# A change to a kernel

A Trainium2 kernel in raw Bass. Each change is traced through the code before it is run; then its result is given, and at the end why.

## The inputs

From the reference program:

~~~python
D_MODEL = 1024
BATCH = 1
SEQ = 512
DEPTH = 1
DEC_BATCH = 8
DEC_SEQ = 8
PAST_LEN = 1024
PAGE_SIZE = 128
POOL_WIDTH = D_MODEL // 2
POOL_WINDOWS = (2, 4, 8, 16)
POOL_GROUPS = len(POOL_WINDOWS)
POOL_GROUP_WIDTH = POOL_WIDTH // POOL_GROUPS
POOL_STATE = max(POOL_WINDOWS) - 1
HEAD_DIM = 64
N_HEADS = (D_MODEL - POOL_WIDTH) // HEAD_DIM
N_KV = 2
REP = N_HEADS // N_KV
NSA_WIDTH = N_HEADS * HEAD_DIM
KV_WIDTH = N_KV * HEAD_DIM
L_CMP = 32
STRIDE = 16
L_SEL = 64
TOP_N = 16
WINDOW = 512
N_BUCKETS = 32
MAX_DIST = 128
D_FF = ((8 * D_MODEL // 3 + 127) // 128) * 128
IN_WIDTH = POOL_WIDTH + NSA_WIDTH + 6 * KV_WIDTH + 3 * N_HEADS
ALPHA = (2.0 * DEPTH) ** 0.25
BETA = (8.0 * DEPTH) ** -0.25
Q_BLOCK = 64
LN_EPS = 1e-5
NEG = -1e30
kernel_name = "hymba_pool_nsa_macaron_decode_step"
~~~

The reference program's inputs, by name, type and shape:

~~~text
x_prompt: float32 [1, 512, 1024]
x_sample: float32 [8, 8, 1024]
c_prompt: float32 [1, 1024]
c_sample: float32 [8, 1024]
cache_k_cmp: float32 [1, 80, 128, 2, 64]
cache_v_cmp: float32 [1, 80, 128, 2, 64]
cache_k_slc: float32 [1, 80, 128, 2, 64]
cache_v_slc: float32 [1, 80, 128, 2, 64]
page_table: int32 [8, 8]
state_k_win: float32 [1, 8, 512, 2, 64]
state_v_win: float32 [1, 8, 512, 2, 64]
state_pool: float32 [1, 8, 15, 512]
w_ada: float32 [1, 1024, 9216]
b_ada: float32 [1, 9216]
ln_gain: float32 [1, 3, 1024]
ln_bias: float32 [1, 3, 1024]
w_ffn1_in: float32 [1, 1024, 5632]
w_ffn1_out: float32 [1, 2816, 1024]
w_ffn2_in: float32 [1, 1024, 5632]
w_ffn2_out: float32 [1, 2816, 1024]
w_in: float32 [1, 1024, 1816]
w_phi_k1: float32 [1, 2048, 64]
w_phi_k2: float32 [1, 64, 64]
w_phi_v1: float32 [1, 2048, 64]
w_phi_v2: float32 [1, 64, 64]
cmp_pos: float32 [1, 32, 64]
w_pool: float32 [1, 4, 128, 128]
pool_scale: float32 [1, 512]
w_out: float32 [1, 1024, 1024]
rel_bias: float32 [8, 32]
~~~

## The kernel

This version passes the check below. Parts that the changes do not touch are left out, as marked.

~~~python
from contextlib import ExitStack
import numpy as np
import concourse.bass as bass
from concourse import mybir
F32 = mybir.dt.float32
F32R = mybir.dt.float32r
I32 = mybir.dt.int32
ALU = mybir.AluOpType
ACT = mybir.ActivationFunctionType
AX = mybir.AxisListType
P = 128
D = 1024
KT = D // P
TP = 512
NB = 8
NI = 8
TS = NB * NI
T = TP + TS
# ... lines 19 to 21 left out
FT = FF // P
NH, NG, REP, DH = 8, 2, 4, 64
PAST, PAGE = 1024, 128
NPG = PAST // PAGE
WIN = 512
LC, STR = 32, 16
CP = (TP - LC) // STR + 1
CS = (PAST - LC) // STR + 1
# ... lines 30 to 32 left out
PST = 15
# ... lines 34 to 39 left out
EOFF = 128
BTW = EOFF + PAST + NI
# ... lines 42 to 66 left out
def build(nc, x_prompt, x_sample, c_prompt, c_sample, cache_k_cmp, cache_v_cmp, cache_k_slc, cache_v_slc,
# ... lines 68 to 72 left out
    ds = bass.ds
    with ExitStack() as ctx:
        def sb(name, shape, dt=F32, where=ctx):
            return where.enter_context(nc.sbuf_tensor(name, shape, dt))
        def sem(name):
            return ctx.enter_context(nc.semaphore(name))
        XT = sb("XT", [P, KT, T])
        RAW = sb("RAW", [P, 2, WCH])
# ... lines 81 to 86 left out
        IDN = sb("IDN", [P, P])
        ONE = sb("ONE", [P, P])
        IX = sb("IX", [1, NB * NPG], I32)
        T2 = sb("T2", [P, 2, T])
# ... lines 91 to 94 left out
        MU = sb("MU", [P, T])
# ... lines 96 to 102 left out
        AR2N, AR1N = 2 * KT * T, 2 * FT * T
        AR2 = sb("AR2", [P, AR2N])
        AR1 = sb("AR1", [P, AR1N])
        def carve(ar, size, sizes):
            at, out = 0, {}
            for name, n in sizes:
                out[name] = ar[:, at:at + n]
                at += n
            assert at <= size, (at, size)
            return out
# ... lines 113 to 115 left out
        ps = ctx.enter_context(nc.psum_tensor("ps", [P, 8, 512], F32))
        BTD = nc.dram_tensor("bt_dram", [NH, BTW], F32, kind="Internal").ap()
# ... lines 118 to 163 left out
        def load_chunk(sp, n, slot, parts, inc_before):
            sp.wait_ge(split_done, n + 1)
            for dst, src in parts:
                sp.dma_start(dst, src).then_inc(raw_full[slot], 16)
# ... lines 168 to 177 left out
        def hi(act, n, slot, full):
            act.wait_ge(raw_full[slot], full)
            act.wait_ge(chunk_mm, n + 1)
            nc.scalar.activation(WH[:, slot, :], RAW[:, slot, :], ACT.Copy).then_inc(hi_done, 1)
# ... lines 182 to 202 left out
        def split_args(ph, j, it=None, per=0):
# ... lines 204 to 231 left out
        def mod_hi(act, m, i):
            act.wait_ge(u32_ready, KT * i + m + 1)
            nc.scalar.activation(UH[:, m, :], T2[:, m % 2, :], ACT.Copy).then_inc(uh_done, 1)
# ... lines 235 to 248 left out
        def ln_dve(dve, i, mod):
# ... lines 250 to 257 left out
            dve.sem_inc(var_ready, 1)
# ... lines 259 to 269 left out
        def ln_act(act, i, mod):
            for m in range(KT):
                act.wait_ge(centered, KT * i + m + 1)
                act.wait_ge(sq_used, KT * i + m + 1)
                nc.scalar.activation(T2[:, m % 2, :], XT[:, m, :], ACT.Square).then_inc(sq_ready, 1)
# ... lines 275 to 284 left out
        def residual(dve, m, s, gate, count):
            dve.wait_ge(chunk_mm, count)
# ... lines 287 to 341 left out
        def in_act(act, i, a, it, j, nxt):
# ... lines 343 to 347 left out
            else:
                act.wait_ge(slot_free[1], SL0[a][1] + 2 + it * 2 + j // 2)
                nc.scalar.activation(HH[:, ds(f, 1), :], T2[:, 0, :].unsqueeze(1), ACT.Copy).then_inc(hh_done, 1)
        def in_dve(dve, i, a, it, j, nxt):
            lo(dve, *nxt)
            f = it * 2 + j // 2
            if j % 2 == 1:
# ... lines 355 to 357 left out
                nc.vector.tensor_tensor(tok2(T2[:, 0, :]), tok2(MU[:, :]), psv(1), ALU.mult).then_inc(slot_free[1], 1)
                dve.wait_ge(hh_done, FT * (i - 1) + 1 + f)
                nc.vector.tensor_tensor(HL[:, ds(f, 1), :], T2[:, 0, :].unsqueeze(1),
                                        HH[:, ds(f, 1), :].bitcast(F32), ALU.subtract).then_inc(hl_done, 1)
        def ffn_dve(dve, i):
# ... lines 363 to 388 left out
            dve.sem_inc(sum_ready, 1)
# ... lines 390 to 416 left out
        def ada_load(sp, q, slot):
            sp.wait_ge(ada_mm, q + 1)
            sp.dma_start(AW[:, slot, :].rearrange("p (k n) -> p k n", k=KT),
                         wav[:, :, ds(q * P, P)]).then_inc(ada_full[slot], 16)
        def ada_pe(pe, bank, t, slot, before):
            half = (before // 2)
            pe.wait_ge(ada_full[slot], 16 * (half + 1) + 8 * (t - slot))
            for k in range(KT):
                mm = nc.tensor.matmul(ps[:, bank, ds(t * NC, NC)], AW[:, slot, k * P:(k + 1) * P], CT[:, k, :],
                                      start=(k == 0), stop=(k == KT - 1))
            mm.then_inc(ada_mm, 1)
        def ada_evac(dst, bank, n):
            nc.vector.tensor_tensor(ADA[:, dst:dst + n, :],
                                    ps[:, bank, 0:n * NC].rearrange("p (t c) -> p t c", c=NC),
                                    PV[:, dst:dst + n].unsqueeze(2).to_broadcast([P, n, NC]), ALU.add)
# ... lines 432 to 437 left out
                nc.vector.tensor_scalar(ADA[:, GATE[q]:GATE[q] + 8, :], ADA[:, GATE[q]:GATE[q] + 8, :], 0.5, None, ALU.mult)
            nc.vector.drain()
        v1 = carve(AR1, AR1N, [("QT", 15 * T), ("NAT", 5 * 768), ("VCN", NB * P), ("KCS", 512), ("KCP", 32), ("VCP", P),
                               ("GN", 96), ("GR", 16), ("QB", 512), ("WPL", 512), ("PX", 1584),
# ... lines 442 to 448 stand in the diff
        nat_a, nat_d = sem("nat_a"), sem("nat_d")
        kv_out = sem("kv_out")
        def win_parts(slot, c0, c1):
            wv = w_in[0].rearrange("(k p) n -> p k n", p=P)
            dst = RAW[:, slot, :].rearrange("p (k n) -> p k n", k=KT)
            return [(dst[:, :, 0:64], wv[:, :, c0]), (dst[:, :, 64:128], wv[:, :, c1])]
        NATG = []
        for t in range(5):
            NATG.append((t, (MKC, MVC, MKS, MVS), NAT[:, t, 0:512]))
            NATG.append((t, (MKW, MVW), NAT[:, t, 512:768]))
        for k, t in enumerate((3, 4)):
            NATG.append((t, (0, 1, 2, 3), NATP[:, k, :]))
        def attn_sp(sp):
            a = "w_in"
            n0 = CH0[a]
            with sp.Fori(0, 2) as it:
                for j in range(2):
                    c = (it * 2 + j) * P
                    load_chunk(sp, it * 2 + (n0 + j), (n0 + j) % 2, win_parts((n0 + j) % 2, ds(c, 64), ds(c + 64, 64)), None)
# ... lines 468 to 472 left out
            with sp.Fori(0, 3) as it:
                for j in range(2):
                    c = (it * 2 + j) * P + 1024
                    load_chunk(sp, it * 2 + (n0 + 8 + j), (n0 + j) % 2, win_parts((n0 + j) % 2, ds(c, 64), ds(c + 64, 64)), None)
            wv = w_in[0].rearrange("(k p) n -> p k n", p=P)
            slot = n0 % 2
            dst = RAW[:, slot, :].rearrange("p (k n) -> p k n", k=KT)
            load_chunk(sp, n0 + 14, slot, [(dst[:, :, 12 * q:12 * q + 12], wv[:, :, 1792 + 12 * q:1804 + 12 * q])
# ... lines 481 to 483 left out
            def out_load(q, j):
                slot = (n0 + j) % 2
                cols = ds((q + j) * P, P)
                dst = RAW[:, slot, :].rearrange("p (k n) -> p k n", k=KT)
                load_chunk(sp, q + (n0 + j), slot,
                           [(dst[:, 0:4, :], wo[0:512, cols].rearrange("(k p) n -> p k n", p=P))]
                           + [(dst[64 * g:64 * g + 64, 4:8, :],
                               wo[512 + 256 * g:768 + 256 * g, cols].rearrange("(r d) n -> d r n", d=DH)) for g in range(2)],
                           None)
# ... lines 493 to 524 stand in the diff
            with nc.allow_non_contiguous_dma(reason="a few gates"):
                for b in range(2):
                    for c in range(3):
                        sp.dma_start(GR[64 * b:64 * b + 64, :, c:c + 1],
                                     bass.AP(GD.tensor, c * NB * 64 + b * 64, [[1, 64], [128, 4], [1, 1]])).then_inc(gr_in, 16)
            sp.wait_ge(vc_ready, 1)
            with sp.Fori(0, 4) as it:
                sp.wait_ge(sk_t, it * 6 + 6)
                for b in range(2):
                    for j in range(NPG):
                        page = sp.value_load(IX[0:1, ds(it * 16 + (b * NPG + j), 1)], min_val=0, max_val=79)
                        sp.dma_start(KSN[:, b, j, :], cache_k_slc[0, ds(page, 1)].rearrange("a p g d -> (a p) (g d)")).then_inc(ksn_full, 16)
                    sp.dma_start(KWN[:, b], state_k_win[0, ds(it * 2 + b, 1)].rearrange("a (j p) g d -> p (a j) (g d)", p=P)).then_inc(kwn_full, 16)
                sp.wait_ge(o_t, 4)
                sp.wait_ge(sav_done, it + 1)
                for b in range(2):
                    sp.dma_start(VWN[:, b], state_v_win[0, ds(it * 2 + b, 1)].rearrange("a (j p) g d -> p (a j) (g d)", p=P)).then_inc(vwn_full, 16)
                    for j in range(NPG):
                        page = sp.value_load(IX[0:1, ds(it * 16 + (b * NPG + j), 1)], min_val=0, max_val=79)
                        sp.dma_start(VSN[:, b, j, :], cache_v_slc[0, ds(page, 1)].rearrange("a p g d -> (a p) (g d)")).then_inc(vsn_full, 16)
            with sp.Fori(1, 4) as it:
                for j in range(2):
# ... lines 547 to 553 stand in the diff
            nc.gpsimd.memset(VCP[:, :], 0.0).then_inc(phi_zero, 1)
            nc.gpsimd.memset(v1["QB"][:, :], 0.0)
            for c in range(3):
                pool.dma_start(GD[c].rearrange("b h i -> h b i"),
                               QT[NH * c:NH * c + NH, MG, TP:T].rearrange("h (b i) -> h b i", b=NB)).then_inc(gd_out, 16)
            pool.drain()
            for g in range(2):
                qb = nc.gpsimd.tensor_copy(QB[64 * g:64 * g + 64, :, 32 * g:32 * g + 32].rearrange("p b (r i) -> p r b i", r=4),
                                           QT[64 * g:64 * g + 64, 4:8, TP:T].rearrange("p r (b i) -> p r b i", b=NB))
            qb.then_inc(qb_ready, 1)
            for k, (dp, dsm) in enumerate(((p_kc, s_kc), (p_vc, s_vc), (p_ks, s_ks), (p_vs, s_vs), (p_kw, s_kw), (p_vw, s_vw))):
# ... lines 565 to 568 left out
                pool.dma_start(dp[0, 0].rearrange("(t p) g d -> p t (g d)", p=P), NAT[:, 0:4, c:c + P]).then_inc(kv_out, 16)
                row = dsm[0] if k < 4 else dsm[0, :, WIN - NI:WIN]
                pool.dma_start(row.rearrange("b t g d -> b t (g d)"), NAT[0:TS, 4, c:c + P]).then_inc(kv_out, 16)
            for dst, src in ((s_kw, state_k_win), (s_vw, state_v_win)):
                pool.dma_start(dst[0, :, 0:WIN - NI].rearrange("b t g d -> b (t g d)").rearrange("b (x y) -> b x y", y=1024),
                               src[0, :, NI:WIN].rearrange("b t g d -> b (t g d)").rearrange("b (x y) -> b x y", y=1024)).then_inc(kv_out, 16)
# ... lines 575 to 590 stand in the diff
                nc.gpsimd.tensor_copy(C_[:, :, 0:PST], EXS[:, g])
                nc.gpsimd.tensor_copy(C_[:, :, PST:PST + NI], QT[:, g, TP:T].rearrange("p (b t) -> p b t", b=NB))
                cur, nxt, cs_, ns_ = A_, B_, C_, D_
                s = 1
                while s < w:
# ... lines 596 to 604 left out
                nc.gpsimd.tensor_scalar(ns_[:, :, PST:23], cs_[:, :, PST:23], 1.0 / w, 0.0, ALU.mult, ALU.add)
                pool.drain()
                nc.gpsimd.tensor_tensor(QT[:, g, 0:TP], nxt[:, 16:528], QT[:, g, 0:TP], ALU.subtract)
                us = QT[:, g, TP:T].rearrange("p (b t) -> p b t", b=NB)
                nc.gpsimd.tensor_tensor(us, ns_[:, :, PST:23], us, ALU.subtract).then_inc(pooled, 1)
            pool.wait_ge(o_t, 4)
            pool.wait_ge(vnw_in, 32)
            with pool.Fori(0, 4) as it:
                pool.wait_ge(ss_mm, it + 1)
                nc.gpsimd.tensor_copy(QBS.rearrange("p (b n) -> p b n", b=2), QB[:, ds(it * 2, 2), :])
                nc.gpsimd.tensor_copy(KCSS[:, 0:2 * CS], KCS[:, ds(it * (2 * CS), 2 * CS)])
                nc.gpsimd.tensor_copy(KTS[:, :, PAST:PAST + NI], QT[:, MKS, ds(it * 16 + TP, 16)].rearrange("p (b i) -> p b i", b=2))
                nc.gpsimd.tensor_copy(KTW[:, :, WIN:WIN + NI],
                                      QT[:, MKW, ds(it * 16 + TP, 16)].rearrange("p (b i) -> p b i", b=2)).then_inc(sq_copy, 1)
# ... lines 619 to 629 stand in the diff
            with pe.Fori(0, 7) as it:
                for j in range(2):
                    pe.wait_ge(slot_free[j], SL0[a][j] + 1 + it)
                    product(pe, it * 2 + (CH0[a] + j), (CH0[a] + j) % 2, j, 0, KT, UH, UL, True, True)
            pe.wait_ge(slot_free[0], SL0[a][0] + 8)
            product(pe, CH0[a] + 14, CH0[a] % 2, 0, 0, KT, UH, UL, True, True)
            pe.wait_ge(win_done, 15)
            for k, (t, tiles, dst) in enumerate(NATG):
                n = P if t < 4 else TS
                if k >= 4:
                    pe.wait_ge((nat_a, nat_d)[k % 2], (k - 4) // 2 + 1)
                for q, m in enumerate(tiles):
                    mm = nc.tensor.transpose(ps[0:n, k % 4, q * P:(q + 1) * P], QT[:, m, t * P:t * P + n], IDN[:, :])
                mm.then_inc(nat_t, 1)
            pe.wait_ge(nat_a, NA_ALL)
            pe.wait_ge(nat_d, ND_ALL)
            for t in range(4):
# ... lines 647 to 665 stand in the diff
                nc.tensor.matmul(ps[0:CS, b // 4, (b % 4) * P:(b % 4 + 1) * P], HG[:, b * CS:(b + 1) * CS], W2V[:, :],
                                 start=True, stop=True)
            nc.tensor.matmul(ps[0:CP, 2, 0:P], HG[:, NB * CS:NB * CS + CP], W2V[:, :], start=True, stop=True).then_inc(cmp2, 1)
            pe.wait_ge(vc_ready, 1)
            for g in range(NG):
                for r in range(REP):
                    for t in range(4):
                        o = r * P + t * 32
                        mm = nc.tensor.matmul(ps[:, g, o:o + 32], QT[64 * g:64 * g + 64, 4 + r, t * P:(t + 1) * P],
                                              KCP[64 * g:64 * g + 64, 0:32], start=True, stop=True)
            mm.then_inc(cs_mm, 1)
            pe.wait_ge(cp_ready, 1)
            for h in range(NH):
                mm = nc.tensor.transpose(ps[:, 2 + h // 4, (h % 4) * P:(h % 4 + 1) * P],
                                         v1["PCX"][:, h * P:(h + 1) * P], IDN[:, :])
# ... lines 681 to 693 left out
            with pe.Fori(0, REP) as it:
                pe.wait_ge(qs_ready, it + 1)
                def scores(i):
# ... lines 697 to 699 left out
                    nc.tensor.matmul(ps[:, i % 4, 0:n], QS[64 * g:64 * g + 64, t * P:(t + 1) * P],
                                     QT[64 * g:64 * g + 64, (MKS, MKW)[br], 0:n], start=True, stop=True).then_inc(s_mm, 1)
# ... lines 702 to 745 left out
            with pe.Fori(0, 4) as it:
# ... lines 747 to 756 left out
                for k in range(6):
                    pe.wait_ge((sk_a, sk_d)[k % 2], it * 3 + (k // 2 + 1))
                    for j in range(4):
                        src = KSN[:, k // 2, 4 * (k % 2) + j, :] if k < 4 else KWN[:, k - 4, j, :]
# ... lines 761 to 764 left out
                nc.tensor.transpose(ps[:, 6, 0:P], SX[:, XC0:XC0 + P], IDN[:, :]).then_inc(sct, 1)
# ... lines 766 to 774 left out
                nc.tensor.matmul(ps[:, 6, 128:128 + NBLK], SPC[0:CS, :], COV[0:CS, :], start=True, stop=True).then_inc(im1, 1)
                pe.wait_ge(im_ready, it + 1)
                nc.tensor.matmul(ps[:, 6, 160:160 + NBLK], RSUM[:, :], IM[:, :], start=True, stop=True).then_inc(im2, 1)
                for k, (eng_sem, cnt, cols) in enumerate(((sp_win, 1, [XW0 + j * P for j in range(4)]),
# ... lines 779 to 812 left out
                nc.tensor.transpose(ps[:, 6, 256:384], OW[:, :], IDN[:, :]).then_inc(so_t, 1)
# ... lines 814 to 819 left out
        def attn_act(act):
            a = "w_in"
            def evac(m, s, scale, n):
                act.wait_ge(chunk_mm, n + 3)
                dst = QT[:, ds(m, 1), :].rearrange("p a (h t) -> p (a h) t", h=2)
                nc.scalar.activation(dst, psv(s), ACT.Copy, scale=scale).then_inc(slot_free[s], 1)
            for m0, its, scale in ((0, 2, 1.0), (4, 2, QSC), (8, 3, 1.0)):
                with act.Fori(0, its) as it:
# ... lines 828 to 833 left out
            nc.scalar.activation(tok2(QT[0:24, MG, :]), ps[0:24, 0:2, 0:HT], ACT.Sigmoid).then_inc(slot_free[0], 1)
            act.drain()
            act.sem_inc(win_done, 15)
            for k, (t, tiles, dst) in enumerate(NATG):
                if k % 2 == 0:
                    n = P if t < 4 else TS
                    act.wait_ge(nat_t, k + 1)
                    nc.scalar.activation(dst[0:n], ps[0:n, k % 4, 0:len(tiles) * P], ACT.Copy).then_inc(nat_a, 1)
# ... lines 842 to 860 stand in the diff
            act.wait_ge(phi_zero, 1)
            for t in range(4):
                cp = nc.scalar.activation(VCP[32 * t:32 * t + CP, :], ps[0:CP, 2, 0:P], ACT.Copy)
            cp.then_inc(vc_ready, 1)
# ... lines 865 to 871 stand in the diff
            nc.scalar.activation(PTC[:, 0:4, :].rearrange("p h n -> p (h n)"), ps[:, 2, :], ACT.Copy).then_inc(cpt_a, 1)
            with act.Fori(0, REP) as it:
                for i in range(16):
                    g, t, br = item(i)
                    n = (t + 1) * P
# ... lines 877 to 879 left out
                    if i % 2 == 1:
# ... lines 881 to 884 left out
                        nc.scalar.activation(PT[:, 0, 0:nk], ps[:, 4, 0:nk], ACT.Copy).then_inc(pt_a, 1)
            for r in range(2):
                act.wait_ge(o_t, r + 1)
                nc.scalar.activation(QT[:, 4 + r, 0:TP], ps[:, r, :], ACT.Copy).then_inc(o_a, 1)
# ... lines 889 to 893 left out
            with act.Fori(0, 4) as it:
                def keys(k):
                    act.wait_ge(sk_t, it * 6 + (k + 7))
                    dst = KTS[:, k // 2, 0:512] if k < 4 else KTW[:, 0, 0:512]
                    nc.scalar.activation(dst, ps[:, 4, :], ACT.Copy).then_inc(sk_a, 1)
# ... lines 899 to 907 left out
                nc.scalar.activation(SPC[0:CS, :], ps[0:CS, 6, 0:P], ACT.Copy).then_inc(spc_ev, 1)
# ... lines 909 to 912 left out
                nc.scalar.activation(SPT[:, 0:512], ps[:, 4, :], ACT.Copy).then_inc(sp_a, 1)
# ... lines 914 to 917 left out
                nc.scalar.activation(SPT[:, 1024:1536], ps[:, 4, :], ACT.Copy).then_inc(sp_a, 1)
                act.wait_ge(so_t, it + 1)
                for g in range(2):
                    so = nc.scalar.activation(QT[64 * g:64 * g + 64, 4:8, ds(it * 16 + TP, 16)].rearrange("p r (b i) -> p r b i", b=2),
                                              ps[0:64, 6, 256:384].rearrange("p (b g r i) -> p g r b i", b=2, g=2, r=4)[:, g],
                                              ACT.Copy)
# ... lines 924 to 927 left out
            act.wait_ge(kv_out, 16 * KV_STORES)
            for m in range(KT):
                nc.scalar.activation(UH[:, m, :], QT[:, m, :], ACT.Copy).then_inc(uh_done, 1)
            for j in range(8):
                hi(act, *split_args(*next_chunk("w_out", j)))
        def attn_dve(dve):
# ... lines 934 to 936 left out
                lo(dve, n, slot)
            for k, (t, tiles, dst) in enumerate(NATG):
                if k % 2 == 1:
                    n = P if t < 4 else TS
# ... lines 941 to 960 stand in the diff
            nc.vector.drain()
            nc.vector.tensor_reduce(NM8[:, :, :], PCX[:, :, :, :], AX.X, ALU.min)
            nc.vector.drain()
            nc.vector.tensor_tensor(PCX[:, :, :, :], NM8[:, :, :].unsqueeze(3).to_broadcast([P, NH, 4, 32]), PCX[:, :, :, :],
                                    ALU.subtract).then_inc(cx_ready, 1)
            dve.wait_ge(ct2_ready, 1)
            nc.vector.tensor_reduce(SUMC[:, :, :], PCX[:, :, :, :], AX.X, ALU.add)
            nc.vector.drain()
            nc.vector.reciprocal(WC[:, :, :], SUMC[:, :, :])
            nc.vector.scalar_tensor_tensor(out=v1["PCX"][:, :], in0=v1["CB"][:, :], scalar=BIG / 10, in1=v1["PCX"][:, :],
# ... lines 971 to 984 left out
            with dve.Fori(0, REP) as it:
                dve.wait_ge(s_mm, it * 16 + 1)
                nc.vector.tensor_copy(QS.unsqueeze(1), QT[:, ds(it + 4, 1), 0:TP]).then_inc(qs_ready, 1)
# ... lines 988 to 1001 left out
                def combine(g):
# ... lines 1003 to 1008 left out
                    nc.vector.tensor_tensor(TMPO, ps[:, 6 + g, :].rearrange("p (c t n) -> p c t n", c=2, t=4),
                                            WGT[:, g].unsqueeze(3).to_broadcast([P, 2, 4, DH]), ALU.mult).then_inc(comb[g], 1)
# ... lines 1011 to 1023 left out
            dve.sem_inc(on_done, 1)
            for r in range(2, 4):
                dve.wait_ge(o_t, r + 1)
                nc.vector.tensor_copy(QT[:, 4 + r, 0:TP], ps[:, r, :]).then_inc(o_d, 1)
# ... lines 1028 to 1034 left out
            with dve.Fori(0, 4) as it:
                def keys(k):
                    dve.wait_ge(sk_t, it * 6 + (k + 7))
                    dst = KTS[:, k // 2, 512:1024] if k < 4 else KTW[:, 1, 0:512]
                    nc.vector.tensor_copy(dst, ps[:, 5, :]).then_inc(sk_d, 1)
# ... lines 1040 to 1043 left out
                nc.vector.tensor_reduce(NMC, SX[:, XC0:XC0 + CS], AX.X, ALU.min).then_inc(scx, 1)
# ... lines 1045 to 1080 left out
                nc.vector.tensor_reduce(NMS, SX[:, 0:PAST + NI], AX.X, ALU.min).then_inc(sx_slc, 1)
# ... lines 1082 to 1090 left out
                for k in range(4):
                    rows, g = slice(32 * k, 32 * k + 32), k % 2
                    so = nc.vector.tensor_tensor(SO[rows], ps[rows, 7, 0:384].rearrange("p (c n) -> p c n", c=3)[:, :, g * DH:(g + 1) * DH],
                                                 WS[rows].unsqueeze(2).to_broadcast([32, 3, DH]), ALU.mult)
                so.then_inc(so_comb, 1)
                nc.vector.drain()
                nc.vector.tensor_tensor(OW[:, 0:DH], SO[:, 0], SO[:, 1], ALU.add)
                nc.vector.drain()
                nc.vector.tensor_tensor(OW[:, 0:DH], OW[:, 0:DH], SO[:, 2], ALU.add).then_inc(ow_ready, 1)
                nc.vector.drain()
            for m in range(KT):
                dve.wait_ge(uh_done, KT * 2 + m + 1)
                nc.vector.tensor_tensor(UL[:, m, :], QT[:, m, :], UH[:, m, :].bitcast(F32), ALU.subtract).then_inc(u_split, 1)
            nc.vector.memset(RS[:, :], 0.0)
            nc.vector.drain()
            for j in range(8):
                n, slot, _f = split_args(*next_chunk("w_out", j))
                lo(dve, n, slot)
# ... lines 1109 to 1120 stand in the diff
        KSN = v3["KSN"].rearrange("p (b j n) -> p b j n", b=2, j=NPG)
        KWN = v3["KWN"].rearrange("p (b j n) -> p b j n", b=2, j=4)
        VWN = v3["VWN"].rearrange("p (b j n) -> p b j n", b=2, j=4)
        KTS = v3["KTS"].rearrange("p (b t) -> p b t", b=2)
        KTW = v3["KTW"].rearrange("p (b t) -> p b t", b=2)
        base4 = PAST + NI + WIN + NI + 2 * PAST + 4 * WIN
        v4 = carve(AR2[:, base4:AR2N], AR2N - base4, [("X", 4 * 512), ("PT", 2 * 512)])
        X = v4["X"].rearrange("p (s n) -> p s n", s=4)
        PT = v4["PT"].rearrange("p (s n) -> p s n", s=2)
        QS = T2[:, 1, 0:512]
        VCN = v1["VCN"].rearrange("p (b n) -> p b n", b=NB)
        KCS, KCP, VCP = v1["KCS"], v1["KCP"], v1["VCP"]
        GN = v1["GN"].rearrange("p (c h t) -> p c h t", c=3, h=NH)
        GR = v1["GR"][:, 0:12].rearrange("p (a c) -> p a c", a=4)
        QB = v1["QB"].rearrange("p (b n) -> p b n", b=NB)
        WPL = v1["WPL"].rearrange("p (g n) -> p g n", g=4)
        PX = v1["PX"]
        G = v1["G"].rearrange("p (h n) -> p h n", h=NH)
        CB = v1["CB"].rearrange("p (h t c) -> p h t c", h=NH, t=4)
# ... lines 1140 to 1147 stand in the diff
        NMX = MU[:, 0:16]
        SUM = MU[:, 16:32].rearrange("p (g c t) -> p g c t", g=2, c=2)
        WGT = MU[:, 32:48].rearrange("p (g c t) -> p g c t", g=2, c=2)
        NM8 = MU[:, 48:80].rearrange("p (h t) -> p h t", h=NH)
        SUMC = MU[:, 80:112].rearrange("p (h t) -> p h t", h=NH)
        WC = MU[:, 112:144].rearrange("p (h t) -> p h t", h=NH)
        BV = MU[:, 144:146]
        TMPO = T2[:, 0, 0:512].rearrange("p (c t n) -> p c t n", c=2, t=4)
        GD = nc.dram_tensor("gate_dram", [3, NB, NH, NI], F32, kind="Internal").ap()
        phi_zero = sem("phi_zero")
        phi_full = sem("phi_full")
# ... lines 1159 to 1166 stand in the diff
        pconv = sem("pconv")
# ... lines 1168 to 1174 stand in the diff
        spn_in, spn_t, exs_ready = sem("spn_in"), sem("spn_t"), sem("exs_ready")
        pooled = sem("pooled")
        wpl_in = sem("wpl_in")
        pm_mm, pm_done = sem("pm_mm"), sem("pm_done")
        cs_mm, cx_ready, cp_ready, ct2_ready = sem("cs_mm"), sem("cx_ready"), sem("cp_ready"), sem("ct2_ready")
# ... lines 1180 to 1182 left out
        off5 = 15 * T + 5 * 768 + NB * P + 512 + 32 + P + 96 + 16 + 512 + 512 + 1584
        v5 = carve(AR1[:, off5:AR1N], 8192, [("SX", PAST + NI + WIN + NI + P), ("SPT", 14 * P), ("BD", PAST), ("VSN", 2 * PAST), ("KCSS", P),
                                             ("VCSS", 2 * P), ("VNWS", 4 * P), ("QBS", P), ("SPC", P), ("SO", 192), ("OW", P)])
        SX, SPT, BD, KCSS, QBS, SPC, OW = (v5[k] for k in ("SX", "SPT", "BD", "KCSS", "QBS", "SPC", "OW"))
        VSN = v5["VSN"].rearrange("p (b j n) -> p b j n", b=2, j=NPG)
# ... lines 1188 to 1190 left out
        XW0, XC0 = PAST + NI, PAST + NI + WIN + NI
# ... lines 1192 to 1195 left out
        qb_ready = sem("qb_ready")
# ... lines 1197 to 1211 left out
        sct, spc_ev, im1, im_ready, im2 = sem("sct"), sem("spc_ev"), sem("im1"), sem("im_ready"), sem("im2")
        sx_win, sx_slc = sem("sx_win"), sem("sx_slc")
        sp_slc, sp_win = sem("sp_slc"), sem("sp_win")
        sp_t, sp_a, sp_d = sem("sp_t"), sem("sp_a"), sem("sp_d")
        sav_done, so_comb = sem("sav_done"), sem("so_comb")
# ... lines 1217 to 1274 stand in the diff
            nc.scalar.activation(HG[:, 0:NB * CS], ps[:, 4 + kv, 0:NB * CS], ACT.Gelu_apprx_tanh, bias=BV[:, kv:kv + 1])
            nc.scalar.activation(HG[:, NB * CS:NB * CS + CP], ps[:, 6 + kv, 0:CP], ACT.Gelu_apprx_tanh,
                                 bias=BV[:, kv:kv + 1]).then_inc(hg_ready, 1)
        block = ctx.enter_context(nc.Block())
        @block.sync
        def _(sp):
            sp.dma_start(CN[0:1, :], c_prompt).then_inc(c_in, 16)
            sp.dma_start(CN[1:NC, :], c_sample).then_inc(c_in, 16)
            for at, src in ((PV_BADA, b_ada[0].rearrange("(t p) -> t p", p=P)),
# ... lines 1284 to 1286 left out
                sp.dma_start(PVN[at:at + src.shape[0], :], src).then_inc(vec_in, 16)
            for t in range(4):
                sp.dma_start(XN[:, t, :], x_prompt[0, t * P:(t + 1) * P, :]).then_inc(x_in, 16)
            sp.dma_start(XN[0:TS, 4, :], x_sample.rearrange("b t n -> (b t) n")).then_inc(x_in, 16)
            sp.dma_start(TAB[0:NH, :], rel_bias).then_inc(tab_in, 16)
            sp.dma_start(IX[:, :], page_table.rearrange("(a b) n -> a (b n)", a=1)).then_inc(ix_in, 16)
# ... lines 1293 to 1299 left out
            for t in range(5):
                sp.wait_ge(y_a, t + 1)
                sp.wait_ge(y_d, t + 1)
                dst = y_p[0, t * P:(t + 1) * P, :] if t < 4 else y_s.rearrange("b t n -> (b t) n")
                sp.dma_start(dst, YN[0:P if t < 4 else TS, t % 2, :]).then_inc(y_out[t % 2], 16)
# ... lines 1305 to 1308 left out
        def _(pool):
# ... lines 1310 to 1346 left out
            pool.dma_start(BTD, BT[0:NH, :]).then_inc(bt_out, 16)
# ... lines 1348 to 1350 left out
        def _(act):
            act.sem_inc(kt_a, 2)
            act.sem_inc(sk_a, 1)
            act.sem_inc(so_a, 1)
# ... lines 1355 to 1357 left out
            nc.scalar.activation(CT[:, :, :], ps[:, 6, 0:KT * NC].rearrange("p (k c) -> p k c", c=NC),
                                 ACT.Copy).then_inc(ct_ready, 1)
            for f in range(KT):
# ... lines 1361 to 1363 left out
                nc.scalar.activation(XT[:, f, TP:T], ps[:, 2 * s + 1, 0:TS], ACT.Copy).then_inc(slot_free[s], 1)
# ... lines 1365 to 1374 left out
            YN = AR1[:, 0:2 * D].rearrange("p (s n) -> p s n", s=2)
            for t in range(5):
                s, n = t % 2, (P if t < 4 else TS)
                act.wait_ge(y_t, t + 1)
                if t >= 2:
                    act.wait_ge(y_out[s], 16 * (t // 2))
                nc.scalar.activation(YN[0:n, s, 0:512], ps[0:n, 2 * s, :], ACT.Copy).then_inc(y_a, 1)
        @block.tensor
        def _(pe):
            pe.sem_inc(chunk_mm, 2)
# ... lines 1385 to 1391 stand in the diff
            pe.sem_inc(sk_t, 6)
            pe.sem_inc(ss_mm, 1)
            pe.sem_inc(sav_done, 1)
            pe.wait_ge(consts, 1)
            pe.wait_ge(c_silu, 1)
            for k in range(KT):
                mm = nc.tensor.transpose(ps[:, 6, k * NC:(k + 1) * NC], CSL[0:NC, k * P:(k + 1) * P], IDN[0:NC, 0:NC])
            mm.then_inc(c_t, 1)
            pe.wait_ge(vec_in, 64)
            nc.tensor.transpose(ps[:, 7, 0:PV_N], PVN[0:PV_N, :], IDN[0:PV_N, 0:PV_N]).then_inc(pv_t, 1)
            pe.wait_ge(x_in, 80)
            for f in range(KT):
                s = f % 2
                pe.wait_ge(slot_free[s], f // 2 + 1)
                for t in range(4):
                    nc.tensor.transpose(ps[:, 2 * s, t * P:(t + 1) * P], XN[:, t, f * P:(f + 1) * P], IDN[:, :])
                nc.tensor.transpose(ps[:, 2 * s + 1, 0:TS], XN[0:TS, 4, f * P:(f + 1) * P],
                                    IDN[0:TS, 0:TS]).then_inc(x_t, 1)
# ... lines 1410 to 1432 left out
        def _(dve):
            dve.sem_inc(split_done, 2)
            dve.sem_inc(hl_done, 1)
            dve.sem_inc(kt_d, 2)
            dve.sem_inc(x_ready, 4)
            dve.sem_inc(comb[0], 1)
            dve.sem_inc(comb[1], 1)
            dve.sem_inc(sk_d, 1)
            dve.sem_inc(sx_slc, 1)
            dve.sem_inc(so_comb, 1)
            dve.sem_inc(slot_free[0], 1)
            dve.sem_inc(slot_free[1], 1)
# ... lines 1445 to 1497 left out
~~~

## The check

Each version is built for the chip and then run in the instruction-level simulator with its race detector on. The run must end, and the outputs must be finite and agree with the reference within bounds. A version can fail by a data race, a semaphore race, a deadlock, NaN or inf, wrong values, a read of memory that it has not written, or a refusal by the build. The simulator fills memory that was never written with NaN and refuses most reads of bytes that still belong to an earlier tile.

## Change 1, to the kernel above

~~~diff
--- before.py
+++ after.py
@@ -442,7 +442,7 @@
                                ("G", 4096), ("CB", 1024), ("PCX", 1024), ("ONAT", 2048)])
         QT = v1["QT"].rearrange("p (m t) -> p m t", m=15)
         NAT = v1["NAT"].rearrange("p (t n) -> p t n", t=5)
-        NATP = v1["PCX"].rearrange("p (t n) -> p t n", t=2)
+        NATP = v1["PX"][:, 0:1024].rearrange("p (t n) -> p t n", t=2)
         MKC, MVC, MKS, MVS, MKW, MVW, MG = 8, 9, 10, 11, 12, 13, 14
         win_done = sem("win_done")
         nat_t = sem("nat_t")
@@ -493,32 +493,31 @@
             out_load(0, 0)
             out_load(0, 1)
             sp.wait_ge(win_done, 15)
-            sp.dma_start(POSN[0:LC, :], cmp_pos[0]).then_inc(pos_in, 16)
+            sp.dma_start(POSN[0:LP, :], cmp_pos[0].rearrange("(l q) d -> l (q d)", q=2)).then_inc(pos_in, 16)
+            sp.dma_start(SPN[0:NB * PST, :], state_pool[0].rearrange("b t n -> (b t) n")).then_inc(spn_in, 16)
+            for kv, w1 in enumerate((w_phi_k1, w_phi_v1)):
+                sp.dma_start(WPHI[:, kv], w1[0].rearrange("(l p) h -> p l h", p=P)).then_inc(phi_full, 16)
             sp.wait_ge(phi_zero, 1)
-            phi_load(sp, w_phi_k1, 0)
             for W2, src in ((W2K, w_phi_k2), (W2V, w_phi_v2)):
                 for g in range(2):
                     sp.dma_start(W2[64 * g:64 * g + 64, 64 * g:64 * g + 64], src[0]).then_inc(phi2_full, 16)
             sp.wait_ge(ix_in, 16)
             page_loads(sp, cache_k_cmp, 0)
+            page_loads(sp, cache_v_cmp, 1)
             sp.wait_ge(ada_mm, 2 + 72)
             sp.wait_ge(bt_out, 32)
             sp.dma_start(GS[:, :, :], bass.AP(BTD.tensor, 1, [[1, P], [BTW, 4], [1, 512]])).then_inc(gs_in, 16)
-            sp.dma_start(SPN[0:NB * PST, :], state_pool[0].rearrange("b t n -> (b t) n")).then_inc(spn_in, 16)
             sp.dma_start(WPL[:, :, :], w_pool[0].rearrange("g p n -> p g n")).then_inc(wpl_in, 16)
-            sp.wait_ge(conv_done, 5)
-            phi_load(sp, w_phi_v1, 1)
-            page_loads(sp, cache_v_cmp, 4)
+            sp.wait_ge(kt_t, 4 + 16)
+            sp.dma_start(GS1[:, :, :], bass.AP(BTD.tensor, 1 + 4 * BTW, [[1, P], [BTW, 4], [1, 512]])).then_inc(gs1_in, 16)
             sp.wait_ge(rev_done, 1)
-            sp.dma_start(GS[:, :, :], bass.AP(BTD.tensor, 1 + 4 * BTW, [[1, P], [BTW, 4], [1, 512]])).then_inc(gs_in, 16)
-            sp.wait_ge(rev_done, 2)
             for b in range(2):
                 sp.dma_start(AWF[64 * b:64 * b + 64, 0:PAST + NI],
                              bass.AP(BTD.tensor, EOFF - 7, [[BTW, NH], [1, NI], [1, PAST + NI]])).then_inc(gs_in, 16)
                 sp.dma_start(AWF[64 * b:64 * b + 64, 1032:1032 + WIN + NI],
                              bass.AP(BWD.tensor, EOFF - 7, [[BWW, NH], [1, NI], [1, WIN + NI]])).then_inc(gs_in, 16)
             sp.wait_ge(kv_out, 16 * KV_STORES)
-            sp.wait_ge(rev_done, 3)
+            sp.wait_ge(rev_done, 2)
             for c, src in enumerate((s_vs[0], s_vw[0, :, WIN - NI:WIN])):
                 sp.dma_start(VNW[0:NI, :, c, :], src.rearrange("b i g d -> i b (g d)")).then_inc(vnw_in, 16)
             sp.wait_ge(gd_out, 48)
@@ -547,7 +546,6 @@
                     out_load(it * 2, j)
         def attn_pool(pool):
             pool.wait_ge(win_done, 15)
-            nc.gpsimd.memset(v2["WPHI"][:, :], 0.0)
             nc.gpsimd.memset(v2["W2K"][:, :], 0.0)
             nc.gpsimd.memset(v2["W2V"][:, :], 0.0)
             nc.gpsimd.memset(KCP[:, :], 0.0)
@@ -575,16 +573,17 @@
             pool.dma_start(s_pool[0, :, 0:PST - NI], state_pool[0, :, NI:PST]).then_inc(kv_out, 16)
             pool.wait_ge(nat_a, NA_ALL)
             pool.wait_ge(nat_d, ND_ALL)
-            pool.dma_start(p_pool[0, 0], NATP[P - PST:P, 0, :]).then_inc(kv_out, 16)
-            pool.dma_start(s_pool[0, :, PST - NI:PST], NATP[0:TS, 1, :]).then_inc(kv_out, 16)
+            pool.dma_start(p_pool[0, 0], NATP[P - PST:P, 0, :]).then_inc(natp_out, 16)
+            pool.dma_start(s_pool[0, :, PST - NI:PST], NATP[0:TS, 1, :]).then_inc(natp_out, 16)
             A_, B_ = PX[:, 0:528], PX[:, 528:1056]
             C_ = PX[:, 1056:1240].rearrange("p (b t) -> p b t", b=NB)
             D_ = PX[:, 1240:1424].rearrange("p (b t) -> p b t", b=NB)
+            pool.wait_ge(nat_t, 12)
+            pool.wait_ge(exs_ready, 1)
+            pool.wait_ge(natp_out, 32)
             pool.drain()
             nc.gpsimd.memset(A_[:, 0:16], 0.0)
             nc.gpsimd.memset(B_[:, 0:16], 0.0)
-            pool.wait_ge(nat_t, 12)
-            pool.wait_ge(exs_ready, 1)
             for g, w in enumerate(POOLW):
                 pool.drain()
                 nc.gpsimd.tensor_copy(A_[:, 16:528], QT[:, g, 0:TP])
@@ -619,11 +618,11 @@
                 pool.wait_ge(sav_done, it + 1)
                 nc.gpsimd.tensor_copy(VCSS[0:CS], VCN[0:CS, ds(it * 2, 2), :])
                 nc.gpsimd.tensor_copy(VNWS[0:NI], VNW[0:NI, ds(it * 2, 2)]).then_inc(sv_copy, 1)
-        KV_STORES = 12 + 2 + 1 + 2
+        KV_STORES = 12 + 2 + 1
         NA_KV, ND_KV, NA_ALL, ND_ALL = 5, 5, 6, 6
         def final_waits(sp):
             sp.wait_ge(kv_out, 16 * KV_STORES)
-            pass
+            sp.wait_ge(natp_out, 32)
         def attn_pe(pe):
             a = "w_in"
             pe.wait_ge(u_split, KT * 2)
@@ -647,19 +646,21 @@
                 mm = nc.tensor.transpose(ps[:, 4, t * 32:t * 32 + 24], QT[0:24, MG, t * P:(t + 1) * P], IDN[0:24, 0:24])
             mm.then_inc(gn_t, 1)
             pe.wait_ge(pos_in, 16)
-            nc.tensor.transpose(ps[0:DH, 5, 0:LC], POSN[0:LC, :], IDN[0:LC, 0:LC]).then_inc(pos_t, 1)
+            nc.tensor.transpose(ps[:, 5, 0:LP], POSN[0:LP, :], IDN[0:LP, 0:LP]).then_inc(pos_t, 1)
+            pe.wait_ge(spn_in, 16)
+            for g in range(4):
+                mm = nc.tensor.transpose(ps[:, 6, g * 120:g * 120 + 120], SPN[0:120, g * P:(g + 1) * P], IDN[0:120, 0:120])
+            mm.then_inc(spn_t, 1)
             pe.wait_ge(gn_ready, 1)
-            pe.wait_ge(pos_ready, 2)
+            pe.wait_ge(exs_ready, 1)
+            pe.wait_ge(phi_full, 32)
+            prompt_conv(pe, 0)
             compress_pe(pe, 0)
+            prompt_conv(pe, 1)
             pe.wait_ge(phi2_full, 64)
             pe.wait_ge(hg_ready, 1)
-            nc.tensor.matmul(ps[:, 0, 0:NB * CS], W2K[:, :], HG[:, 0:NB * CS], start=True, stop=True)
-            nc.tensor.matmul(ps[:, 1, 0:CP], W2K[:, :], HG[:, NB * CS:NB * CS + CP], start=True, stop=True).then_inc(cmp2, 1)
-            pe.wait_ge(spn_in, 16)
-            for g in range(4):
-                mm = nc.tensor.transpose(ps[:, 4, g * 120:g * 120 + 120], SPN[0:120, g * P:(g + 1) * P], IDN[0:120, 0:120])
-            mm.then_inc(spn_t, 1)
-            pe.wait_ge(kc_ready, 1)
+            nc.tensor.matmul(ps[:, 4, 0:NB * CS], W2K[:, :], HG[:, 0:NB * CS], start=True, stop=True)
+            nc.tensor.matmul(ps[:, 6, 0:CP], W2K[:, :], HG[:, NB * CS:NB * CS + CP], start=True, stop=True).then_inc(cmp2, 1)
             compress_pe(pe, 1)
             pe.wait_ge(hg_ready, 2)
             for b in range(NB):
@@ -842,19 +843,16 @@
             act.wait_ge(gn_t, 1)
             nc.scalar.activation(GN.rearrange("p c h t -> p (c h) t"),
                                  ps[:, 4, 0:P].rearrange("p (t n) -> p n t", t=4)[:, 0:24, :], ACT.Copy).then_inc(gn_ready, 1)
-            act.wait_ge(pos_t, 1)
-            for g in range(2):
-                nc.scalar.activation(POS[64 * g:64 * g + 64, :], ps[0:DH, 5, 0:LC], ACT.Copy).then_inc(pos_ready, 1)
+            act.wait_ge(spn_t, 1)
+            nc.scalar.activation(EXS.rearrange("p g b t -> p (g b t)"), ps[:, 6, 0:480], ACT.Copy).then_inc(exs_ready, 1)
+            act.wait_ge(pm_ready, 2)
+            prompt_blocks(act, 1)
             compress_evac(act, 0, 0)
             compress_gelu(act, 0)
+            compress_evac(act, 1, 0)
+            compress_gelu(act, 1)
             act.wait_ge(gs_in, 16)
             nc.scalar.activation(G[:, 0:4, :], GS[:, :, ::-1], ACT.Copy).then_inc(rev_done, 1)
-            act.wait_ge(spn_t, 1)
-            nc.scalar.activation(EXS.rearrange("p g b t -> p (g b t)"), ps[:, 4, 0:480], ACT.Copy).then_inc(exs_ready, 1)
-            compress_evac(act, 1, 0)
-            compress_gelu(act, 1)
-            act.wait_ge(gs_in, 32)
-            nc.scalar.activation(G[:, 4:8, :], GS[:, :, ::-1], ACT.Copy).then_inc(rev_done, 1)
             act.wait_ge(cmp2, 2)
             for b in range(2):
                 nc.scalar.activation(VCN[0:CS, 4 * b:4 * b + 4, :], ps[0:CS, b, :].rearrange("p (b n) -> p b n", b=4), ACT.Copy)
@@ -865,7 +863,7 @@
             act.wait_ge(cx_ready, 1)
             nc.scalar.activation(PCX[:, :, :, :].rearrange("p h t c -> p (h t c)"),
                                  PCX[:, :, :, :].rearrange("p h t c -> p (h t c)"), ACT.Exp).then_inc(ct2_ready, 1)
-            act.wait_ge(gs_in, 96)
+            act.wait_ge(gs_in, 80)
             nc.scalar.activation(SBI[:, :], AWF[:, 0:PAST + NI][:, ::-1], ACT.Copy)
             nc.scalar.activation(WBI[:, :], AWF[:, 1032:1032 + WIN + NI][:, ::-1], ACT.Copy).then_inc(rev_done, 1)
             act.wait_ge(cpt, 1)
@@ -941,20 +939,24 @@
                     dve.wait_ge(nat_t, k + 1)
                     nc.vector.tensor_copy(dst[0:n], ps[0:n, k % 4, 0:len(tiles) * P]).then_inc(nat_d, 1)
             dve.wait_ge(win_done, 15)
+            dve.wait_ge(pos_t, 1)
+            prompt_blocks(dve, 0)
             compress_evac(dve, 0, 1)
             dve.wait_ge(cmp2, 1)
             dve.wait_ge(phi_zero, 1)
-            nc.vector.tensor_copy(KCS[:, 0:NB * CS], ps[:, 0, 0:NB * CS])
-            nc.vector.tensor_copy(KCP[:, 0:CP], ps[:, 1, 0:CP]).then_inc(kc_ready, 1)
+            nc.vector.tensor_copy(KCS[:, 0:NB * CS], ps[:, 4, 0:NB * CS])
+            nc.vector.tensor_copy(KCP[:, 0:CP], ps[:, 6, 0:CP]).then_inc(kc_ready, 1)
             compress_evac(dve, 1, 1)
+            dve.wait_ge(conv_done, 2)
+            dve.wait_ge(gs1_in, 16)
+            nc.vector.tensor_copy(G[:, 4:8, :], GS1[:, :, ::-1])
             nc.vector.memset(v1["CB"][:, :], BIG)
             nc.vector.drain()
-            dve.wait_ge(rev_done, 2)
+            dve.wait_ge(rev_done, 1)
             for t in range(4):
                 n, m0 = 8 * t + 7, 384 - P * t + 31
                 nc.vector.tensor_copy(CB[:, :, t, 0:n], G[:, :, m0:m0 + STR * (n - 1) + 1:STR])
             nc.vector.drain()
-            dve.wait_ge(kv_out, 16 * KV_STORES)
             dve.wait_ge(cs_mm, 1)
             for g in range(NG):
                 nc.vector.tensor_tensor(v1["PCX"][:, g * 512:g * 512 + 512], ps[:, g, :], v1["CB"][:, g * 512:g * 512 + 512], ALU.add)
@@ -1109,12 +1111,14 @@
                 residual(dve, j, j % 2, 1, CH0["w_out"] + j + 3)
             nc.vector.drain()
             dve.sem_inc(sum_ready, 1)
-        v2 = carve(AR2, AR2N, [("WPHI", LC * P), ("KTB", 2 * PAST), ("PG", 2 * PAST), ("W2K", P), ("W2V", P),
-                               ("POS", LC), ("POSN", DH), ("HG", 536)])
-        WPHI = v2["WPHI"].rearrange("p (l n) -> p l n", l=LC)
-        KTB = v2["KTB"].rearrange("p (b t) -> p b t", b=2)
-        PG = v2["PG"].rearrange("p (b j n) -> p b j n", b=2, j=NPG)
-        W2K, W2V, POS, POSN, HG = (v2[k] for k in ("W2K", "W2V", "POS", "POSN", "HG"))
+        v2 = carve(AR2, AR2N, [("WPHI", 2 * (LC // 2) * DH), ("W2K", P), ("W2V", P), ("PM", 4 * (LC // 2) * 32),
+                               ("POSN", P), ("HG", 536), ("PG", 4 * PAST)])
+        LP = LC // 2
+        WPHI = v2["WPHI"].rearrange("p (v l n) -> p v l n", v=2, l=LP)
+        PM = v2["PM"].rearrange("p (v g l n) -> p v g l n", v=2, g=NG, l=LP)
+        PG = v2["PG"].rearrange("p (s j n) -> p s j n", s=4, j=NPG // 2)
+        W2K, W2V, POSN, HG = (v2[k] for k in ("W2K", "W2V", "POSN", "HG"))
+        GS1 = v2["PG"][:, 0:2048].rearrange("p (h n) -> p h n", h=4)
         v3 = carve(AR2, AR2N, [("SBI", PAST + NI), ("WBI", WIN + NI), ("KSN", 2 * PAST), ("KWN", 2 * WIN), ("VWN", 2 * WIN),
                                ("KTS", 2 * (PAST + NI)), ("KTW", 2 * (WIN + NI))])
         SBI, WBI = v3["SBI"], v3["WBI"]
@@ -1140,8 +1144,10 @@
         PTC = v1["CB"].rearrange("p (h n) -> p h n", h=NH)
         PCX = v1["PCX"].rearrange("p (h t c) -> p h t c", h=NH, t=4)
         ONAT = v1["ONAT"].rearrange("p (t n) -> p t n", t=4)
-        SPN = v1["ONAT"][:, 0:512]
-        EXS = v1["ONAT"][:, 512:992].rearrange("p (g b t) -> p g b t", g=4, b=NB)
+        SPN = T2[:, 1, 0:512]
+        EXS = T2[:, 0, 0:480].rearrange("p (g b t) -> p g b t", g=4, b=NB)
+        o8 = AR1N - 256 - 4 * 2048
+        KT8 = AR1[:, o8:o8 + 8192].rearrange("p (g b t) -> p g b t", g=NG, b=NB)
         AWF = AW[:, :, :].rearrange("p s n -> p (s n)")
         GS = AWF.rearrange("p (h n) -> p h n", h=4)
         VNW = AWF.rearrange("p (b c n) -> p b c n", b=NB, c=2)
@@ -1159,8 +1165,9 @@
         phi2_full = sem("phi2_full")
         pos_in = sem("pos_in")
         pos_t = sem("pos_t")
-        pos_ready = sem("pos_ready")
-        pg_full = [sem("pg_full0"), sem("pg_full1")]
+        pm_ready = sem("pm_ready")
+        natp_out = sem("natp_out")
+        pg_full = [sem(f"pg_full{s}") for s in range(4)]
         kt_t = sem("kt_t")
         kt_a, kt_d = sem("kt_a"), sem("kt_d")
         conv_done = sem("conv_done")
@@ -1168,7 +1175,7 @@
         hg_ready = sem("hg_ready")
         cmp2 = sem("cmp2")
         kc_ready, vc_ready = sem("kc_ready"), sem("vc_ready")
-        gs_in = sem("gs_in")
+        gs_in, gs1_in = sem("gs_in"), sem("gs1_in")
         rev_done = sem("rev_done")
         cb_ready = sem("cb_ready")
         gn_t, gn_ready = sem("gn_t"), sem("gn_ready")
@@ -1217,58 +1224,73 @@
         ow_ready, so_t, so_a = sem("ow_ready"), sem("so_t"), sem("so_a")
         def item(i):
             return i // 8, (i % 8) // 2, i % 2
-        def phi_load(sp, w1, count):
-            for g in range(2):
-                sp.dma_start(WPHI[64 * g:64 * g + 64, :, 64 * g:64 * g + 64],
-                             w1[0].rearrange("(l d) h -> d l h", d=DH)).then_inc(phi_full, 16)
-        def page_loads(sp, pool_in, q0):
-            with sp.Fori(0, 4) as it:
-                sp.wait_ge(kt_t, it * 4 + (4 * q0 + 4))
-                for b in range(2):
+        def page_loads(sp, pool_in, kv):
+            with sp.Fori(0, 2) as it:
+                for b in range(4):
+                    sp.wait_ge(kt_t, it * 4 + (8 * kv + b + 1))
                     for j in range(NPG):
-                        page = sp.value_load(IX[0:1, ds(it * 16 + (b * NPG + j), 1)], min_val=0, max_val=79)
-                        sp.dma_start(PG[:, b, j, :], pool_in[0, ds(page, 1)].rearrange("a p g d -> (a p) (g d)")).then_inc(pg_full[b], 16)
+                        page = sp.value_load(IX[0:1, ds(it * 32 + (b * NPG + j), 1)], min_val=0, max_val=79)
+                        sp.dma_start(PG[64 * (j % 2):64 * (j % 2) + 64, b, j // 2, :],
+                                     pool_in[0, ds(page, 1)].rearrange("a (t q) g d -> (a t) (q g d)", q=2)).then_inc(pg_full[b], 16)
+        def prompt_conv(pe, kv):
+            pe.wait_ge(pm_ready, 2 * kv + 2)
+            for l in range(LP):
+                for g in range(NG):
+                    mm = nc.tensor.matmul(ps[64 * g:64 * g + 64, 6 + kv, 0:32], WPHI[:, kv, l, :], PM[:, kv, g, l, :],
+                                          start=(l == 0), stop=(l == LP - 1))
+            mm.then_inc(pconv, 1)
         def compress_pe(pe, kv):
-            pe.wait_ge(phi_full, 32 * (kv + 1))
-            for l in range(LC):
-                nc.tensor.matmul(ps[:, 6 + kv, 0:CP], WPHI[:, l, :], QT[:, MKC + kv, l:l + STR * (CP - 1) + 1:STR],
-                                 start=(l == 0), stop=(l == LC - 1))
-            for l in range(LC):
-                mm = nc.tensor.matmul(ps[:, 6 + kv, 32:33], WPHI[:, l, :], POS[:, l:l + 1],
-                                      start=(l == 0), stop=(l == LC - 1))
-            mm.then_inc(pconv, 1)
-            with pe.Fori(0, 4) as it:
-                q = it + 4 * kv
-                pe.wait_ge(kt_a, q * 2 + 2)
-                pe.wait_ge(kt_d, q * 2 + 2)
-                for b in range(2):
-                    pe.wait_ge(pg_full[b], q * 128 + 128)
-                    for c in range(2):
+            with pe.Fori(0, 2) as it:
+                for b in range(4):
+                    n = it * 4 + (8 * kv + b)
+                    pe.wait_ge(kt_a, n + 1)
+                    pe.wait_ge(kt_d, n + 1)
+                    pe.wait_ge(pg_full[b], it * 128 + (256 * kv + 128))
+                    for q in range(2):
                         for j in range(4):
-                            mm = nc.tensor.transpose(ps[:, 2 * b + c, j * P:(j + 1) * P], PG[:, b, 4 * c + j, :], IDN[:, :])
-                        mm.then_inc(kt_t, 1)
-                pe.wait_ge(kt_a, q * 2 + 4)
-                pe.wait_ge(kt_d, q * 2 + 4)
-                for l in range(LC):
-                    mm = nc.tensor.matmul(ps[:, 4 + kv, ds(it * 2 * CS, 2 * CS)], WPHI[:, l, :],
-                                          KTB[:, :, l:l + STR * (CS - 1) + 1:STR], start=(l == 0), stop=(l == LC - 1))
-                mm.then_inc(conv_done, 1)
-        def compress_evac(eng, kv, mine):
-            with eng.Fori(0, 4) as it:
-                q = it + 4 * kv
-                for b in range(2):
-                    bank = 2 * b + mine
-                    eng.wait_ge(kt_t, q * 4 + (4 + bank + 1))
-                    eng.wait_ge(conv_done, q + 1)
-                    dst, src = KTB[:, b, mine * 512:mine * 512 + 512], ps[:, bank, :]
-                    if mine == 0:
-                        nc.scalar.activation(dst, src, ACT.Copy).then_inc(kt_a, 1)
+                            mm = nc.tensor.transpose(ps[:, 2 * (b % 2) + q, j * P:(j + 1) * P], PG[:, b, j, q * P:(q + 1) * P],
+                                                     IDN[:, :])
+                    mm.then_inc(kt_t, 1)
+            pe.wait_ge(kt_a, 8 * kv + 10)
+            pe.wait_ge(kt_d, 8 * kv + 10)
+            for l in range(LP):
+                for g in range(NG):
+                    mm = nc.tensor.matmul(ps[64 * g:64 * g + 64, 4 + kv, 0:NB * CS], WPHI[:, kv, l, :],
+                                          KT8[:, g, :, l:l + 8 * (CS - 1) + 1:8], start=(l == 0), stop=(l == LP - 1))
+            mm.then_inc(conv_done, 1)
+        def prompt_blocks(eng, kv):
+            for g in range(NG):
+                for q in range(2):
+                    src = QT[64 * g:64 * g + 64, MKC + kv, :]
+                    src = bass.AP(src.tensor, src.offset + q, [list(src.ap[0]), [2, LP], [STR, CP]])
+                    dst = PM[64 * q:64 * q + 64, kv, g, :, 0:CP]
+                    if kv:
+                        nc.scalar.activation(dst, src, ACT.Copy)
                     else:
-                        nc.vector.tensor_copy(dst, src).then_inc(kt_d, 1)
+                        nc.vector.tensor_copy(dst, src)
+            for g in range(NG):
+                if kv:
+                    nc.scalar.activation(PM[:, kv, g, :, CP], ps[:, 5, 0:LP], ACT.Copy).then_inc(pm_ready, 1)
+                else:
+                    nc.vector.tensor_copy(PM[:, kv, g, :, CP], ps[:, 5, 0:LP]).then_inc(pm_ready, 1)
+        def compress_evac(eng, kv, q):
+            with eng.Fori(0, 2) as it:
+                for b in range(4):
+                    eng.wait_ge(kt_t, it * 4 + (8 * kv + b + 5))
+                    if kv:
+                        eng.wait_ge(conv_done, 1)
+                    for g in range(NG):
+                        dst = KT8[64 * q:64 * q + 64, g, ds(it * 4 + b, 1), :]
+                        src = ps[64 * g:64 * g + 64, 2 * (b % 2) + q:2 * (b % 2) + q + 1, :]
+                        if q == 0:
+                            ev = nc.scalar.activation(dst, src, ACT.Copy)
+                        else:
+                            ev = nc.vector.tensor_copy(dst, src)
+                    ev.then_inc((kt_a, kt_d)[q], 1)
         def compress_gelu(act, kv):
             act.wait_ge(pconv, kv + 1)
-            act.wait_ge(conv_done, 1 + 4 * (kv + 1))
-            nc.scalar.activation(BV[:, kv:kv + 1], ps[:, 6 + kv, 32:33], ACT.Copy)
+            act.wait_ge(conv_done, kv + 1)
+            nc.scalar.activation(BV[:, kv:kv + 1], ps[:, 6 + kv, CP:CP + 1], ACT.Copy)
             act.drain()
             if kv:
                 act.wait_ge(cmp2, 1)
@@ -1385,7 +1407,6 @@
             pe.sem_inc(ada_mm, 2)
             pe.sem_inc(sq_used, 2)
             pe.sem_inc(kt_t, 4)
-            pe.sem_inc(conv_done, 1)
             pe.sem_inc(s_mm, 1)
             pe.sem_inc(t_done, 4)
             pe.sem_inc(av_done, 2)
~~~

### Trace

1. Hunks in order.
- NATP moves from PCX to PX[:,0:1024].
- SP: POSN becomes LP=16 rows, SPN and both WPHI halves load early, pages go through 4 slots, a second bias buffer GS1 is added, gs_in totals 80, rev_done totals 2.
- Pool: WPHI memset removed; p_pool/s_pool stores count on natp_out; three waits move ahead of the PX memsets; KV_STORES is 15.
- PE: pos transpose into bank 5, spn into bank 6, prompt_conv, compress_pe, cmp2 in banks 4 and 6; kc_ready wait removed.
- ACT and DVE: prompt_blocks added, evacuations reordered, G split between the engines, DVE's kv_out wait removed.
- Carves: v2 rebuilt; SPN/EXS move to T2; KT8 laid over AR1; semaphores renamed or added; initial conv_done increment removed.

2. Space. FT=22 and T=576, so AR1N=25344. v1: QT to 8640, NAT 12480, VCN 13504, KCS 14016, KCP 14048, VCP 14176, GN 14272, GR 14288, QB 14800, WPL 15312, PX 16896, G 20992, CB 22016, PCX 23040, ONAT 25088. `o8 = AR1N - 256 - 4 * 2048` is 16896, so KT8 covers exactly G, CB, PCX and ONAT. v2: WPHI 2048, W2K/W2V to 2304, PM 4352, POSN 4480, HG 5016, PG 9112, against AR2N=9216. Both fit.

3. Does anything touch G, CB, PCX or ONAT while KT8 lives? NATP, SPN and EXS have left. ACT writes G[0:4] after compress_gelu(1), which waits conv_done 2. DVE writes G[4:8] and CB behind `dve.wait_ge(conv_done, 2)`. PCX follows on DVE. The second KT8 fill waits conv_done 1. Closed by those waits.

4. NATP in PX. A_ and B_ cover PX 0:1056. Pool issues both stores after nat_a/nat_d, then `pool.wait_ge(natp_out, 32)` precedes the memsets. Two stores give 32. final_waits also takes 32. kv_out now has 12+2+1=15 stores, matching KV_STORES.

5. Page ring. kt_t starts at 4. SP waits `it * 4 + (8 * kv + b + 1)`: kv=0,it=0 needs 1..4 and passes; it=1,b=0 needs 5, slot 0's first transpose done; kv=1,it=0,b=0 needs 9, n=4 done; the last needs 16, n=11 done. Each slot gets 8×16=128 per trip; PE asks 128, 256, 384, 512. kt_t ends at 20, and GS1 (slots 0 and 1) waits 4+16. Closed.

6. PSUM banks 0 to 3. kt_a and kt_d start at 2; PE waits n+1, which means n-2 is evacuated, the previous user of that bank pair. n=0 asks 1; n=10 asks 11; conv asks 10 and 18, every evacuation of its kv. ACT reads the even bank, DVE the odd. Evacuations wait 5+n: 5 for n=0, 20 for n=15. Counts agree.

7. Bank 5 is read by both engines in prompt_blocks: does that collide? The PSUM page of the Trainium skill counts two simultaneous reads as a collision. DVE increments pm_ready on its two bank-5 copies, and ACT has `act.wait_ge(pm_ready, 2)` first. PE rewrites bank 5 only in conv kv=1, after prompt_conv(1) took pm_ready 4. Ordered.

8. Other banks. Bank 4: GN read, then gn_ready before the conv. Bank 6: EXS read, then exs_ready before prompt_conv(0). cmp2 into 4 and 6 follows hg_ready 1, after the gelu's reads. In the changed code, bank 7 is only written by prompt_conv(1) and read by the second gelu.

9. Two groups interleave in one bank, g=0 at partitions 0:64 and g=1 at 64:128, each with start at l=0. The PSUM page of the Trainium skill gives the zero region as bank × written quadrants. Quadrants 0–1 and 2–3 are separate, so neither start clears the other.

10. Arithmetic. WPHI row (2l+q)*64+d sits at partition 64q+d, column l. A page row holds tokens 2t and 2t+1; page j lands at partitions 64*(j%2), column block j//2, so the transposed column is pair j*64+t. KT8 holds token 2p+q at partition half q. Block c at pair 8c+l is token 16c+2l+q. The last index is 15+496=511, in range. Moving size is 8×63=504. PM takes offset q, steps 2 and 16, last token 1+30+480=511. Column 31 is pos, read as `CP:CP+1`. POSN transposed is (q d) by l, matching. PM's 32 columns are all written for both halves before pm_ready.

11. The removed kc_ready wait: cs_mm reads KCP, written by DVE. DVE's KCP copy precedes compress_evac(1,1) in its FIFO, and PE takes kt_d 18 before conv kv=1, ahead of cs_mm. The same count covers DVE's reads of banks 4 and 6.

12. Deadlock walk. PE needs exs_ready from ACT, which needs only spn_t; pm_ready 2 from DVE needs pos_t, issued earlier. DVE waits cmp2 1, which needs hg_ready 1 and phi2_full 64; Pool's phi_zero depends only on win_done. SP's GS load follows page_loads(1), and ACT waits gs_in only after evacuating kv=1. No cycle appears.

13. gs_in: 16, then four more make 80; those four wait rev_done 1, after the G read of GS. rev_done reaches 2 with WBI, and VNW waits 2. DVE's wait before the CB copies asks rev_done 1.

14. v3/v4 over v2. SBI/WBI (0:1552) follow gelu(1), after WPHI's last read. KSN and KWN (1552:4624) wait vc_ready, so PM and HG are spent. X begins at 5648 over GS1; the scores need qs_ready from DVE, which follows its GS1 copy.

15. T2. SPN loads after win_done; DVE's QS write comes after cs_mm, which PE issues after the spn transposes. EXS shares T2[:,0] with TMPO: what orders Pool's last EXS read before DVE's TMPO? The earlier home, ONAT 512:992, was also written by the attention, so an ordering must exist there, but lines 971 to 1023 are partly left out. Whether it precedes the first TMPO write is not printed. This stays a residual risk, with no printed fault.

16. DVE's removed kv_out wait guarded NATP inside PCX; NATP is gone from there, and ACT still waits kv_out before reusing UH. `[..., ::-1]` on DVE reads SBUF; the new copies are single-input and use partition starts 0 and 64, which raises no two-input quadrant matter.

17. Weighing: no printed line leads to a failure. The riskiest new access is KT8 over G/CB/PCX/ONAT, closed by `dve.wait_ge(conv_done, 2)` and the gelu's conv_done wait; the unseen part is EXS against TMPO. The forecast is a pass, with a data race as the main alternative.

Verdict before the run: it passes the check (chance of passing: 70 in 100).

### Result

The version passed the check.

## Why change 1 passed

A near version failed with a data race:

~~~text
RaceCondition: Serialization hazard (Pool instruction with Q7 core 0 writing SBUF partitions 64-79 then Pool instruction with Q7 core 4 writing SBUF partitions 64-79): the earlier instruction is Pool instruction #82 and engine Pool is only synchronized with Pool instructions through #80 when the current instruction issues; two Q7 cores both reading, or both writing, the same 16 SBUF partitions at the same time can corrupt data and hang the Pool engine (seen on trn2 hardware). Make the Pool engine wait for the earlier instruction's completion before it issues the current one.
Earlier instruction:
[cut]
~~~

From that version to this one:

~~~diff
--- before.py
+++ after.py
@@ -582,4 +582,5 @@
             pool.wait_ge(exs_ready, 1)
             pool.wait_ge(natp_out, 32)
+            pool.drain()
             nc.gpsimd.memset(A_[:, 0:16], 0.0)
             nc.gpsimd.memset(B_[:, 0:16], 0.0)
~~~

The fragile place is Pool's run from the QB copies to the memsets of PX. The copy for g = 1 writes `QB[64 * g:64 * g + 64, ...]`, so its operand starts at partition 64 and its Q7 core 0 serves 64-79. `nc.gpsimd.memset(A_[:, 0:16], 0.0)` starts at partition 0, so its core 4 serves 64-79. The bytes differ, but the message's rule concerns two cores both writing the same 16 partitions at the same time.

The change moves two waits ahead of the drain and adds a third: `nat_t` comes from PE, `exs_ready` from ACT, `natp_out` from DMAs. None shows that Pool's own copy has finished; `qb_ready` is incremented by the copy, but no printed Pool line waits on it. The GPSIMD page agrees that program order is no barrier between the cores.

What orders them is the `pool.drain()` kept after `pool.wait_ge(natp_out, 32)`. The near version differs only by lacking it, and its message names core 0 then core 4 writing 64-79, with Pool synchronised through #80 while the earlier instruction is #82. The pair's text is cut; the g = 1 copy and the A_ memset are the likely pair. The kernel before the change held the same drain before those memsets.

On a chip. No chip run of this version is shown, and a pass in the simulator leaves that open.

The trace in hindsight. The forecast was right, but its reasons miss the place that could most easily break: step 4 checked only the stores against the memsets and never asked what orders Pool's QB copies before them, and step 17 named KT8 the riskiest access. One step is false. Step 1: "three waits move ahead of the PX memsets"; two move (`nat_t`, `exs_ready`) and `natp_out` is new. The other counts recompute: 16896, 25344, 9112, 20, 80, 15, 504. Step 15 inferred EXS's order against TMPO from left-out lines; the pass reports no race there in the simulator, though the ordering line stays unprinted. The passing run showed no deadlock from the `rev_done` waits of step 13.

To carry over. When waits around a Pool drain are moved or added, check that something still waits for Pool's own earlier compute: operands starting at partitions 64 and 0 put different Q7 cores on the same 16 partitions, and semaphores from PE, ACT or DMA do not by themselves show that the earlier Pool instruction is done.
